# A change to a kernel

A Trainium2 kernel in raw Bass. Each change is traced through the code before it is run; then its result is given, and at the end why.

## The inputs

From the reference program:

~~~python
D_MODEL = 1024
BATCH = 1
SEQ = 1024
DEPTH = 2
CHUNK = 64
HEAD_DIM = 64
A_Q_HEADS = 8
A_KV_HEADS = 2
A_WINDOW = 128
A_WINDOW_CHUNKS = A_WINDOW // CHUNK
B_HEADS = 8
SB_BLOCK = 128
C_HEADS = 16
C_LEFT_CHUNKS = 8
C_REL_CLIP = 256
C_REL_SIZE = (CHUNK - 1) + C_REL_CLIP + 1
T5_BUCKETS = 32
T5_MAX_DIST = 128
N_GROUPS = 4
EXPERTS_PER_GROUP = 8
N_EXPERTS = N_GROUPS * EXPERTS_PER_GROUP
D_EXPERT = 512
MOE_TOP_K = 2
MOE_BLOCK = 128
DEEPNORM_ALPHA = (2 * DEPTH) ** 0.25
DEEPNORM_BETA = (8 * DEPTH) ** -0.25
LN_EPS = 1e-5
NEG_INF = -1e30
N_EVEN = (DEPTH + 1) // 2
N_ODD = DEPTH // 2
A_Q_W = A_Q_HEADS * HEAD_DIM
A_KV_W = A_KV_HEADS * HEAD_DIM
B_W = B_HEADS * HEAD_DIM
AB_SPLIT_SIZES = (A_Q_W, A_KV_W, A_KV_W, B_W, B_W, B_W)
AB_IN = sum(AB_SPLIT_SIZES)
AB_OUT = A_Q_W + B_W
C_W = C_HEADS * HEAD_DIM
kernel_name = "hybrid_swa_stickbreak_chunkattn_hmoe"
_drawn_inputs = setup_inputs
def setup_inputs(seed: int = 0) -> dict:
    key = jax.random.key(seed)
    ks = jax.random.split(key, 18)
    f32 = jnp.float32
    nrm = lambda k, shape, sc: jax.random.normal(k, shape, f32) * sc
    return {
        "x": nrm(ks[0], (BATCH, SEQ, D_MODEL), 1.0),
        "ab_w_in": nrm(ks[1], (N_EVEN, D_MODEL, AB_IN), D_MODEL ** -0.5),
        "ab_w_out": nrm(ks[2], (N_EVEN, AB_OUT, D_MODEL), AB_OUT ** -0.5 * DEEPNORM_BETA),
        "ab_sinks": nrm(ks[3], (N_EVEN, A_Q_HEADS), 0.5),
        "t5_bias": nrm(ks[4], (T5_BUCKETS, A_Q_HEADS), 0.5),
        "c_w_in": nrm(ks[5], (N_ODD, D_MODEL, 3 * C_W), D_MODEL ** -0.5),
        "c_w_out": nrm(ks[6], (N_ODD, C_W, D_MODEL), C_W ** -0.5 * DEEPNORM_BETA),
        "c_rel_bias": nrm(ks[7], (N_ODD, C_HEADS, C_REL_SIZE), 0.5),
        "ln_gain": 1.0 + nrm(ks[8], (DEPTH, 2, D_MODEL), 0.02),
        "ln_bias": nrm(ks[9], (DEPTH, 2, D_MODEL), 0.02),
        "moe_w_group": nrm(ks[10], (DEPTH, D_MODEL, N_GROUPS), D_MODEL ** -0.5),
        "moe_b_group": nrm(ks[11], (DEPTH, N_GROUPS), 0.01),
        "moe_w_router": nrm(ks[12], (DEPTH, N_GROUPS, D_MODEL, EXPERTS_PER_GROUP), D_MODEL ** -0.5),
        "moe_b_router": nrm(ks[13], (DEPTH, N_GROUPS, EXPERTS_PER_GROUP), 0.01),
        "moe_w_gate": nrm(ks[14], (DEPTH, N_EXPERTS, D_MODEL, D_EXPERT), D_MODEL ** -0.5),
        "moe_w_up": nrm(ks[15], (DEPTH, N_EXPERTS, D_MODEL, D_EXPERT), D_MODEL ** -0.5),
        "moe_w_down": nrm(ks[16], (DEPTH, N_EXPERTS, D_EXPERT, D_MODEL), D_EXPERT ** -0.5 * DEEPNORM_BETA),
    }
def setup_inputs(seed=0):
    import zlib
    import numpy as np
    out = dict(_drawn_inputs(seed))
    spreads = {}
    factors = {'ab_sinks': 25.416,
     'c_rel_bias': 2.957,
     'moe_b_group': 17.033,
     'moe_b_router': 7.258,
     't5_bias': 2.956}
    for name, (base, spread) in spreads.items():
        noise = np.random.default_rng([zlib.crc32(name.encode()), seed]).standard_normal(out[name].shape)
        drawn = base * np.exp(spread * noise) if base else spread * noise
        out[name] = jnp.asarray(drawn.astype(out[name].dtype))
    for name, factor in factors.items():
        out[name] = (out[name] * factor).astype(out[name].dtype)
    return out
~~~

## The kernel

This version passes the check below. Parts that the changes do not touch are left out, as marked.

~~~python
import math
from contextlib import ExitStack
import numpy as np
import concourse.bass as bass
import concourse.mybir as mybir
F32 = mybir.dt.float32
F32R = mybir.dt.float32r
BF16 = mybir.dt.bfloat16
I32 = mybir.dt.int32
ALU = mybir.AluOpType
ACT = mybir.ActivationFunctionType
AX = mybir.AxisListType
P = 128
SEQ = 1024
D = 1024
TILES = SEQ // P
CH = D // P
DH = 64
BANK = 512
CHUNK = 64
ALPHA = 4 ** 0.25
LN_EPS = 1e-5
NEG = -1e30
GROUPS, PER_GROUP = 4, 8
EXPERTS = GROUPS * PER_GROUP
FF = 512
FCH = FF // P
PAIRS = 2 * SEQ
EXTRA = PAIRS // P - 1
# ... lines 30 to 32 left out
SLOT_W = 4096
KB = 256
AT_X_HI, AT_X_LO, AT_ROWS, AT_WORK = 0, 32, 64, 96
AT_GATE = 185
# ... lines 37 to 59 left out
class Layer:
    def __init__(self, pairs, first, fills):
# ... lines 62 to 72 left out
        halves = [(i, g) for g in range(2) for i in first]
# ... lines 74 to 91 left out
        count = 0
# ... lines 93 to 102 left out
    def at(self, s):
# ... lines 104 to 108 left out
    def before(self, n):
# ... lines 110 to 131 left out
class Chain:
    def __init__(self, eng, sem, base=0):
        self.eng, self.sem, self.base, self.n = eng, sem, base, 0
    def link(self, ins):
        self.n += 1
        ins.then_inc(self.sem, 1)
        self.eng.wait_ge(self.sem, self.base + self.n)
def build(nc, x, ab_w_in, ab_w_out, ab_sinks, t5_bias, c_w_in, c_w_out, c_rel_bias, ln_gain, ln_bias,
          moe_w_group, moe_b_group, moe_w_router, moe_b_router, moe_w_gate, moe_w_up, moe_w_down, out):
    ctx = ExitStack()
    with ctx:
# ... lines 143 to 172 left out
        def place(kb, elements, dt=F32):
            names[0] += 1
            assert kb * 1024 + elements * (2 if dt == BF16 else 4) <= ARENA_KB * 1024
            return nc.alloc_sbuf_tensor_at(f"arena_{names[0]}", [P, elements], dt, offset=arena0 + int(kb * 1024))[:]
# ... lines 177 to 188 left out
        phase_sems = []
        def sems(*names):
            made = [nc.alloc_semaphore(n) for n in names]
            phase_sems.extend(made)
            return made
        def lasting_sems(*names):
            return [ctx.enter_context(nc.semaphore(n)) for n in names]
        def prime(pool, made):
            for m in made:
                pool.sem_inc(m, 1)
# ... lines 199 to 204 left out
        lines_a_out, lines_c_out, passed = lasting_sems("lines_a_out", "lines_c_out", "passed")
# ... lines 206 to 208 left out
        raw_in_of = [lasting_sems(*[f"raw_{m}_{layer}" for m in range(3)]) for layer in range(2)]
# ... lines 210 to 222 left out
        out_in = lasting_sems(*[f"out_in{c}" for c in range(CH)])
# ... lines 224 to 238 left out
        def split_lo(eng, tile, src, high):
            return eng.tensor_tensor(tile, src, high.bitcast(F32), ALU.subtract)
# ... lines 241 to 244 left out
        class Load:
            def __init__(self):
# ... lines 247 to 249 left out
                x_in = sems(*[f"x_in{t}" for t in range(TILES)])
# ... lines 251 to 337 left out
                def tensor(pe, project):
# ... lines 339 to 357 left out
                    pe.wait_ge(lo_kept, 2 * TILES)
                self.half_ready = lambda pe: pe.wait_ge(lo_kept, TILES)
                self.sync, self.gpsimd, self.scalar, self.vector, self.tensor = sync, gpsimd, scalar, vector, tensor
        def attention(layer, lead):
# ... lines 362 to 367 left out
            WK = AT_WORK
            w_hi = [place(WK + 89 + 8 * b, CH * P, F32R) for b in range(2)] + [place(WK + 16, CH * P, F32R)]
            w_lo = [place(WK + 93 + 8 * b, CH * P, F32R) for b in range(2)] + [place(WK + 24, CH * P, F32R)]
# ... lines 371 to 416 left out
            raw_in = raw_in_of[layer]
            B_TURN, B_PROJ, B_OUT = 4, 6, 7
            def need(eng, sem, n):
                if n > 0:
                    eng.wait_ge(sem, n)
# ... lines 422 to 440 left out
            def _(sp):
# ... lines 442 to 454 left out
                for n in range(len(plan.pairs)):
                    for at, i in enumerate(plan.fills[n]):
                        sp.wait_ge(lo_ready, i if plan.slot[i - 1] == plan.slot[i] else 1)
# ... lines 458 to 464 left out
            def _(pe):
                def project(i, g, part):
                    steps = ((w_hi[w_slot(i)], x_hi), (w_hi[w_slot(i)], x_lo), (w_lo[w_slot(i)], x_hi))
                    for a in range(12 * part, 12 * part + 12):
                        k, c = a // CH, a % CH
                        if a == 0:
                            need(pe, proj_kept, plan.nth[i, g] - (1 if i < plan.first else 0))
                            pe.wait_ge(hi_ready, i + 1)
                            if i == 0 and g == 0:
                                lead.half_ready(pe)
                        if k == 2 and c == 0:
                            pe.wait_ge(lo_ready, i + 1)
# ... lines 477 to 481 left out
                def scores(s):
# ... lines 483 to 490 left out
                    for a, w in places[0][1]:
                        for k, (qs, ks) in enumerate(((q_hi, k_hi), (q_lo, k_hi), (q_hi, k_lo))):
                            for h in range(2):
                                own = slice(DH * h, DH * (h + 1))
                                at = places[h][0] + a
# ... lines 496 to 555 left out
            def keep_turned(eng, copy, s, h, what):
# ... lines 557 to 560 left out
                copy(probs_t[s % 2][h][:, a:b], bank(B_TURN + h)[:, 0:b - a]).then_inc(t_copied[h], 1)
            def free_for(eng, i):
# ... lines 563 to 567 left out
                elif job.m == K and plan.before(n) is not None:
                    for h in range(2):
                        eng.wait_ge(s_ready[h], TILES * (plan.before(n) + 1))
            @block.scalar
            def _(act):
                def split_w(i):
                    act.wait_ge(raw_in[plan.slot[i]], plan.landed[i])
                    if i >= plan.first:
                        act.wait_ge(proj_done, plan.nth[i - 2, 1] + 1)
                    act.copy(w_hi[w_slot(i)], w_raw[plan.slot[i]]).then_inc(hi_ready, 1)
                def keep_half(i, g):
                    job = plan.jobs[i]
                    b, kv = job.pair.n % 2, job.pair.kv
                    cols = half_cols(g)
# ... lines 582 to 584 left out
                    if job.m == Q:
                        act.mul(q_hi[b][:, cols], job_bank(i, g), DH ** -0.5).then_inc(hi_kept, 1)
                    elif job.m == K:
                        act.copy(k_hi[kv][:, cols], job_bank(i, g)).then_inc(hi_kept, 1)
                    if g == 1 and plan.first <= i + 2 < len(plan.jobs):
                        split_w(i + 2)
                def keep_values(s, h):
                    pair, _ = plan.at(s)
                    act.wait_ge(t_ready[h], plan.group[s]["values"] + 1)
                    if plan.before(pair.n) is not None:
                        act.wait_ge(o_ready, TILES * (plan.before(pair.n) + 1))
                    act.copy(v_r[pair.kv][:, half_cols(h)], bank(B_TURN + h)).then_inc(t_copied[h], 1)
# ... lines 597 to 640 left out
            def _(dve):
                chain = Chain(dve, dve_seq)
                def split_w(i):
                    dve.wait_ge(hi_ready, i + 1)
                    split_lo(dve, w_lo[w_slot(i)], w_raw[plan.slot[i]], w_hi[w_slot(i)]).then_inc(lo_ready, 1)
                def keep_half(i, g):
                    job = plan.jobs[i]
                    b, kv = job.pair.n % 2, job.pair.kv
                    cols = half_cols(g)
# ... lines 650 to 653 left out
                    if job.m == Q:
                        dve.scalar_tensor_tensor(out=q_lo[b][:, cols], in0=job_bank(i, g), scalar=DH ** -0.5,
                                                 in1=q_hi[b][:, cols].bitcast(F32), op0=ALU.mult, op1=ALU.subtract
                                                 ).then_inc(proj_kept, 1)
                    elif job.m == K:
                        split_lo(dve, k_lo[kv][:, cols], job_bank(i, g), k_hi[kv][:, cols]).then_inc(proj_kept, 1)
                    else:
                        old = [n for m, n in plan.index if m == V and n < job.pair.n]
                        if old:
                            for h in range(2):
                                dve.wait_ge(t_ready[h], plan.group[TILES * max(old)]["values"] + 1)
                        dve.tensor_copy(v_t[:, cols], job_bank(i, g)).then_inc(proj_kept, 1)
                    if g == 1 and plan.first <= i + 2 < len(plan.jobs):
                        split_w(i + 2)
                def lower(s, h):
                    pair, t = plan.at(s)
# ... lines 670 to 685 left out
                def scale(s):
                    pair, t = plan.at(s)
                    for h in range(2):
                        dve.wait_ge(e_ready[h], s + 1)
                        ins = dve.reciprocal(recip[s % 2][h], rowsum[s % 2][h])
                    chain.link(ins)
# ... lines 692 to 694 left out
                def product(s, h):
                    pair, t = plan.at(s)
# ... lines 697 to 707 left out
                def keep_y(s):
                    pair, t = plan.at(s)
                    dve.wait_ge(o_ready, s + 1)
                    dve.tensor_copy(y_of(layer, pair.n)[:, half_cols(t // 4)], bank(B_OUT)).then_inc(y_kept, 1)
                def begin(s):
                    for h in range(2):
                        if plan.at(s)[0].soft:
# ... lines 715 to 724 left out
                if plan.at(0)[0].soft:
                    scale(0)
                for s in range(plan.steps):
                    pair, t = plan.at(s)
# ... lines 729 to 732 left out
                    if s + 1 < plan.steps and plan.at(s + 1)[0].soft:
# ... lines 734 to 743 left out
            def _(pool):
                lead.gpsimd(pool)
                chain = Chain(pool, pool_seq)
                for n in range(n_soft):
                    pool.wait_ge(bias_in[n % 2], 32 * (n // 2 + 1))
                    first = CHUNK if n_a else 0
                    for h in range(2):
# ... lines 751 to 753 left out
                        ins = pool.memset(bias[n % 2][h][CHUNK:P, width - first - CHUNK:width], NEG)
                    ins.then_inc(bias_ready, 1)
                if has_b:
                    pool.wait_ge(lo_ready, 3)
# ... lines 758 to 764 left out
                    for h in range(2):
                        ins = pool.memset(left[h][:, SEQ:SEQ + 1], 1.0)
                    ins.then_inc(consts_ready, 1)
                    pool.wait_ge(consts_ready, 1)
                    for s in range(soft_steps, plan.steps):
                        pair, t = plan.at(s)
# ... lines 771 to 802 left out
        AT_W_HI, AT_W_LO = AT_WORK + 12, AT_WORK + 44
        class MixerOut:
            def __init__(self, layer, moe):
                self.layer, self.moe = layer, moe
                n = f"_m{layer}"
                w_hi = place(AT_W_HI, CH * D, F32R).rearrange("p (c n) -> p c n", c=CH)
                w_lo = place(AT_W_LO, CH * D, F32R).rearrange("p (c n) -> p c n", c=CH)
                x_t = place(AT_WORK, D)
                gain_bias = place(AT_WORK + 4, 2 * D).rearrange("p (k n) -> p k n", k=2)
                (x_in, par_in, gain_in, yh_kept, yl_kept, wh_ready, wl_ready, mix_ready, added, var_ready, root_ready,
                 normed, x_turned, x_kept, x1_out, log_ready, log_kept, chain_sem, chosen_sent, rank_ready, ones_sent,
                 list_done, slots_ready, exp_sent, exp_done, count_done, extra_sent, extra_done, extras_ready) = sems(
                     *[s + n for s in (
                         "x_in", "par_in", "gain_in", "yh_kept", "yl_kept", "wh_ready", "wl_ready", "mix_ready", "added",
                         "var_ready", "root_ready", "normed", "x_turned", "x_kept", "x1_out", "log_ready",
                         "log_kept", "chain", "chosen_sent", "rank_ready", "ones_sent", "list_done", "slots_ready",
                         "exp_sent", "exp_done", "count_done", "extra_sent", "extra_done", "extras_ready")])
                self.x1_out, self.slots_ready, self.extras_ready = x1_out, slots_ready, extras_ready
                x_src = x[0] if layer == 0 else x2_dram
                N_PAR = 7
                T, G, E = TILES, GROUPS, EXPERTS
                most = 2 * max(len(group) for group in ROUTE_GROUPS)
                pen = Pen(AT_ROUTE)
                gmax, gkey, m1, m2, gap, gate, near = [pen(T) for _ in range(7)]
                gexp = pen(T * G).rearrange("p (t g) -> p t g", t=T)
# ... lines 828 to 836 left out
                assert pen.kb <= 184.5
                one = place(AT_CHOICE, ENTRIES * E, BF16).rearrange("p (f e) -> p f e", f=ENTRIES)
                rank = place(AT_CHOICE + 1, ENTRIES)
                count_row = place(AT_CHOICE + 1.25, E)
                pen = Pen(AT_GATE)
# ... lines 842 to 847 left out
                assert pen.kb <= AT_GATE + 16
# ... lines 849 to 851 left out
                def sync(sp):
# ... lines 853 to 872 left out
                    for k, src in enumerate((ln_gain, ln_bias)):
                        sp.dma_start(gain_bias[:, k, :], src[layer, 0:1, :].to_broadcast([P, D])
                                     ).then_inc(gain_in, 16)
                    sp.wait_ge(wl_ready, CH)
                    moe.fetch(sp, 0, 0)
                    for t in range(T):
                        sp.wait_ge(normed, t + 1)
                        sp.dma_start(x1_dram[t * P:(t + 1) * P, :], rows_all[:, t, :]).then_inc(x1_out, 16)
                    sp.wait_ge(mix_ready, T)
                def tensor(pe):
                    def router(t):
# ... lines 884 to 888 left out
                        mm.then_inc(x_turned, 1)
                    def route_logits(t):
# ... lines 891 to 898 left out
                        mm.then_inc(log_ready, 1)
                    def ranks(g):
# ... lines 901 to 903 left out
                        for i, t in enumerate(ROUTE_GROUPS[g]):
                            cols = rank_bank(g)[:, i * E:(i + 1) * E]
                            mm = pe.matmul(cols, before_bf[:], chosen[:, t, :], start=True, stop=(t == 0))
                            if t > 0:
                                mm = pe.matmul(cols, ones_bf[:], so_far[:, t, :], start=False, stop=True)
# ... lines 909 to 916 left out
                    def product(t, half, c, k, **more):
                        ys, w = ((x_hi, w_hi), (x_lo, w_hi), (x_hi, w_lo))[k]
# ... lines 919 to 975 left out
                def scalar(act):
                    for c in range(CH):
                        split_hi(act, x_hi[:, c, :], y_of(layer, c)).then_inc(yh_kept, 1)
                        act.wait_ge(out_in[c], out_landed[layer][c])
                        split_hi(act, w_hi[:, c, :], out_slots[c]).then_inc(wh_ready, 1)
                    def keep_turned(t):
                        act.wait_ge(x_turned, t + 1)
                        if t >= 1:
                            act.wait_ge(log_ready, t)
                        act.copy(x_t, bank(B_TURN, 2)).then_inc(x_kept, 1)
# ... lines 986 to 1000 left out
                def vector(dve):
                    chain = Chain(dve, chain_sem)
                    L = chain.link
                    for c in range(CH):
                        dve.wait_ge(yh_kept, c + 1)
                        split_lo(dve, x_lo[:, c, :], y_of(layer, c), x_hi[:, c, :]).then_inc(yl_kept, 1)
                        dve.wait_ge(wh_ready, c + 1)
                        split_lo(dve, w_lo[:, c, :], out_slots[c], w_hi[:, c, :]).then_inc(wl_ready, 1)
# ... lines 1009 to 1025 left out
                    def keep_logits(t):
                        dve.wait_ge(log_ready, t + 1)
                        dve.tensor_tensor(logits[:, t, :], bank(B_LOG)[:, 0:G + E], b_route[:], ALU.add
                                          ).then_inc(log_kept, 1)
                    def choose(g):
# ... lines 1031 to 1055 left out
                        for i in range(nt):
                            ins = dve.tensor_tensor(se[:, i, :].rearrange("p (g e) -> p g e", g=G),
                                                    logits[:, t0 + i, G:G + E].rearrange("p (g e) -> p g e", g=G),
                                                    gn[:, i, :].unsqueeze(2).to_broadcast([P, G, PER_GROUP]), ALU.add)
                        L(ins)
                        ones = [one[:, f0 + k * nt:f0 + (k + 1) * nt, :] for k in range(2)]
                        for k, top in enumerate((m1[:, ts], m2[:, ts])):
# ... lines 1063 to 1071 left out
                        ins = dve.tensor_tensor(chosen[:, ts, :], ones[0], ones[1], ALU.add)
                        for t in group[:-1]:
                            L(ins)
                            ins = dve.tensor_tensor(so_far[:, t + 1, :], so_far[:, t, :], chosen[:, t, :], ALU.add)
                        ins.then_inc(chosen_sent, 1)
                        dve.wait_ge(chosen_sent, g + 1)
                        t = group[-1]
                        ins = dve.tensor_tensor(so_far[:, t + 1, :], so_far[:, t, :], chosen[:, t, :], ALU.add)
                        if g == len(ROUTE_GROUPS) - 1:
                            ins.then_inc(chosen_sent, 1)
                        else:
                            L(ins)
# ... lines 1084 to 1200 left out
                def gpsimd(pool):
                    moe.prime(pool)
# ... lines 1203 to 1206 left out
                self.list_extras = list_extras
        ln_pars = place(176, 2 * D).rearrange("p (k n) -> p k n", k=2)
        ln_in = lasting_sems("ln_in")[0]
        class Moe:
            def __init__(self, layer):
                self.layer = layer
                self.n = f"_e{layer}"
                self.raw_in = [lasting_sems(f"raw{w}l{self.n}", f"raw{w}r{self.n}") for w in range(3)]
                names = ("hi0", "hi1", "hi2", "lo0", "lo1", "lo2", "gate_done", "up_done", "down_done",
                         "xt_ready", "xh_kept", "xl_kept", "act_ready", "h_ready",
                         "ht_ready", "hh_kept", "hl_kept", "y_act", "y_dve", "rows_ready", "res_free")
                extra_names = ("x_raw", "x_hi_w", "x_w", "x_idx", "x_row", "x_turn", "x_colh", "x_cols", "x_up",
                               "x_act", "x_h", "x_ht", "x_hth", "x_htl", "x_down", "x_y")
                self.sems = [nc.alloc_semaphore(s + self.n) for s in names]
# ... lines 1221 to 1242 stand in the diff
                 xh_kept, xl_kept, act_ready, h_ready, ht_ready, hh_kept, hl_kept, y_act, y_dve, rows_ready,
                 res_free) = self.sems
                (x_raw, x_hi_w, x_w, x_idx, x_row, x_turn, x_colh, x_cols, x_up, x_act, x_h, x_ht, x_hth, x_htl,
                 x_down, x_y) = self.extra_sems
                phase_sems.extend(self.sems + self.extra_sems)
                rows_in0, rows_in1, y_out0, y_out1, x_rows_in, x_out, rows_sent = sems(
                    *[s + n for s in ("rows_in0", "rows_in1", "y_out0", "y_out1", "x_rows", "x_out", "rows_sent")])
                hi_ready, lo_ready, used = (hi0, hi1, hi2), (lo0, lo1, lo2), (gate_done, up_done, down_done)
                rows_in, y_out = (rows_in0, rows_in1), (y_out0, y_out1)
                GATE, UP, DOWN = 0, 1, 2
                B_GATE, B_UP, B_XT, B_HT, B_Y = (0, 1), 2, 3, 5, 6
                pen = Pen(128)
                w_hi, w_lo = self.w_hi, self.w_lo
                rows = [pen(D) for _ in range(2)]
                c_hi = [pen(D, F32R) for _ in range(2)]
                c_lo = [pen(D, F32R) for _ in range(2)]
                res = [pen(D) for _ in range(2)]
                act_g, hid = pen(FF), pen(FF)
                h_hi, h_lo = pen(FF, F32R), pen(FF, F32R)
                token, row = [pen(8)[:, 0:1].bitcast(I32) for _ in range(2)]
                assert pen.kb <= AT_GATE - 12
                HALF = SLOT_W // 2
                def each(step):
                    for e in range(EXPERTS):
                        step(e, e // 2, e % 2, e == EXPERTS - 1)
                def extra_blocks(eng, body):
                    count = eng.value_load(plan[0:1, EXTRA:EXTRA + 1], min_val=0, max_val=EXTRA)
                    with eng.If(count > 0):
                        with eng.Fori(0, EXTRA) as j:
                            with eng.If(j < count):
                                body(j)
                    return count
                def has_gate(e):
                    return e < EXPERTS
                def column(block, k):
# ... lines 1278 to 1293 stand in the diff
                            for c in range(FCH):
                                mm = pe.matmul(bank(B_Y + s), hs[:, c * P:(c + 1) * P],
                                               ws[:, c * D + s * BANK:c * D + (s + 1) * BANK],
                                               start=(k == 0 and c == 0), stop=(k == 2 and c == FCH - 1),
                                               skip_group_check=True)
                    return mm
                def turn_rows(pe, b):
                    for g in range(2):
                        mm = transpose_group(pe, bank(B_XT + g), rows[b], 4 * g, 4, CH)
                    return mm
                block = open_block()
# ... lines 1305 to 1338 stand in the diff
                @block.gpsimd
                def _(pool):
                    def gather(b, token, sem):
                        pool.indirect_dma_start(out=rows[b], out_offset=None, in_=x1_dram,
                                                in_offset=bass.IndirectOffsetOnAxis(ap=token, axis=0),
                                                bounds_check=SEQ - 1, oob_is_err=False).then_inc(sem, 16)
                    def scatter(b, row, sem):
                        pool.indirect_dma_start(out=o_dram, out_offset=bass.IndirectOffsetOnAxis(ap=row, axis=0),
                                                in_=res[b], in_offset=None,
                                                bounds_check=PAIRS - 1, oob_is_err=False).then_inc(sem, 16)
                    before.gpsimd(pool)
                    for b in range(2):
                        ins = pool.memset(rows[b], 0.0)
                    ins.then_inc(rows_ready, 1)
                    pool.wait_ge(before.x1_out, 16 * TILES)
                    pool.wait_ge(before.slots_ready, 1)
# ... lines 1355 to 1369 left out
                    for e in range(EXPERTS):
                        if e + 3 < EXPERTS:
                            ahead(e + 3)
                        send(e)
                    def more(j):
                        pool.tensor_copy(row, column(j + EXPERTS, 1)).then_inc(x_row, 1)
                        pool.wait_ge(x_row, 1 + j + 1)
                        pool.tensor_copy(token, column(j + EXPERTS, 0)).then_inc(x_idx, 1)
# ... lines 1378 to 1385 left out
                    pool.wait_ge(before.extras_ready, 1)
# ... lines 1387 to 1389 left out
                def _(pe):
# ... lines 1391 to 1394 left out
                    def gate(e, b, mid=None):
                        def wait_hi():
                            pe.wait_ge(hi_ready[GATE], 1 + 2 * (e + 1))
                            pe.wait_ge(xl_kept, 1 + e + 1)
                        def wait_lo():
                            if mid:
                                mid()
                            pe.wait_ge(lo_ready[GATE], 1 + 2 * (e + 1))
                        mm_in(pe, GATE, b, B_GATE[b], wait_hi, wait_lo).then_inc(gate_done, 1)
                    before.tensor(pe)
# ... lines 1405 to 1407 left out
                    def step(e, i, b, last):
                        if not last:
                            turn(e + 1, i + b, 1 - b)
                        def up_hi():
                            pe.wait_ge(hi_ready[UP], 1 + 2 * (e + 1))
                            pe.wait_ge(h_ready, 1 + e)
                        mm_in(pe, UP, b, B_UP, up_hi,
                              lambda: pe.wait_ge(lo_ready[UP], 1 + 2 * (e + 1))).then_inc(up_done, 1)
# ... lines 1416 to 1422 left out
                            gate(e + 1, 1 - b, turn_hidden)
                        def down_hi():
                            pe.wait_ge(hl_kept, 1 + e + 1)
# ... lines 1426 to 1432 stand in the diff
                    def more(j):
                        pe.wait_ge(x_rows_in, 16 * (j + 1))
                        pe.wait_ge(xl_kept, 1 + EXPERTS)
                        turn_rows(pe, 0).then_inc(x_turn, 1)
                        pe.wait_ge(x_cols, 1 + j + 1)
                        pe.wait_ge(x_w, 1 + j + 1)
                        mm_in(pe, GATE, 0, B_GATE[0], lambda: None, lambda: None)
                        mm_in(pe, UP, 0, B_UP, lambda: None, lambda: None).then_inc(x_up, 1)
                        pe.wait_ge(x_h, 1 + j + 1)
# ... lines 1442 to 1448 stand in the diff
                    pe.wait_ge(before.extras_ready, 1)
                    extra_blocks(pe, more)
                @block.scalar
                def _(act):
                    def split(w, e):
                        act.wait_ge(used[w], 1 + e)
# ... lines 1455 to 1461 stand in the diff
                    before.exponentials(act)
                    act.wait_ge(before.x1_out, 16 * TILES)
                    act.wait_ge(xt_ready, 1 + 1)
                    act.copy(c_hi[0], bank(B_XT, 2)).then_inc(xh_kept, 1)
                    split(GATE, 1)
                    def step(e, i, b, last):
# ... lines 1468 to 1470 left out
                        if not last:
                            act.wait_ge(up_done, 1 + e)
                            act.wait_ge(xt_ready, 1 + e + 2)
                            act.copy(c_hi[1 - b], bank(B_XT, 2)).then_inc(xh_kept, 1)
                        split(DOWN, e)
                        if not last:
                            split(UP, e + 1)
                        act.wait_ge(ht_ready, 1 + e + 1)
                        act.wait_ge(down_done, 1 + e)
                        act.copy(h_hi, bank(B_HT)).then_inc(hh_kept, 1)
                        if has_gate(e + 2):
                            split(GATE, e + 2)
                        act.wait_ge(down_done, 1 + e + 1)
                        act.wait_ge(res_free, e + 1)
                        act.copy(res[b][:, 0:BANK], bank(B_Y)).then_inc(y_act, 1)
                    each(step)
                    def more(j):
                        for w in range(3):
# ... lines 1489 to 1495 stand in the diff
                        act.activation(act_g, bank(B_GATE[0]), ACT.Silu).then_inc(x_act, 1)
                        act.wait_ge(x_ht, 1 + j + 1)
                        act.copy(h_hi, bank(B_HT)).then_inc(x_hth, 1)
                    act.wait_ge(down_done, 1 + EXPERTS)
                    act.wait_ge(before.extras_ready, 1)
                    extra_blocks(act, more)
                @block.vector
                def _(dve):
# ... lines 1504 to 1510 stand in the diff
                            split_half(w, e, s)
                    def keep_cols(e, b):
                        dve.wait_ge(xh_kept, 1 + e + 1)
                        split_lo(dve, c_lo[b], bank(B_XT, 2), c_hi[b]).then_inc(xl_kept, 1)
                    before.vector(dve)
                    dve.wait_ge(before.x1_out, 16 * TILES)
                    split(GATE, 0)
                    split(UP, 0)
                    before.pair_weights(dve)
                    keep_cols(0, 0)
                    split(GATE, 1)
                    def step(e, i, b, last):
                        if not last:
                            keep_cols(e + 1, 1 - b)
                        split(DOWN, e)
# ... lines 1526 to 1529 left out
                        if not last:
                            split_half(UP, e + 1, 0)
                        dve.wait_ge(hh_kept, 1 + e + 1)
                        split_lo(dve, h_lo, bank(B_HT), h_hi).then_inc(hl_kept, 1)
                        if not last:
                            split_half(UP, e + 1, 1)
                        if has_gate(e + 2):
                            split(GATE, e + 2)
                        elif not last:
                            before.plan_extras(dve)
                        else:
                            before.mark_extras(dve)
                        dve.wait_ge(down_done, 1 + e + 1)
                        dve.wait_ge(res_free, e + 1)
                        dve.tensor_copy(res[b][:, BANK:2 * BANK], bank(B_Y + 1)).then_inc(y_dve, 1)
                    each(step)
# ... lines 1546 to 1552 stand in the diff
                        dve.wait_ge(x_act, 1 + j + 1)
                        dve.tensor_tensor(hid, act_g, bank(B_UP), ALU.mult).then_inc(x_h, 1)
                        dve.wait_ge(x_hth, 1 + j + 1)
                        split_lo(dve, h_lo, bank(B_HT), h_hi).then_inc(x_htl, 1)
                        dve.wait_ge(x_down, 1 + j + 1)
                        dve.tensor_copy(res[0], bank(B_Y, 2)).then_inc(x_y, 1)
                    before.keep_extras(dve)
                    dve.wait_ge(y_out[0], 8 * EXPERTS)
                    extra_blocks(dve, more)
        rows_in = lasting_sems(*[f"sum_rows{b}" for b in range(4)])
        class Combine:
            def __init__(self, layer):
                self.layer, self.last = layer, layer == 1
                self.firsts = [place(AT_WORK + kb, D) for kb in (44, 62, 70, 32)]
                self.seconds = [place(AT_WORK + kb, D) for kb in (48, 66, 74, 40)]
                self.rows = [place(AT_ROWS + 4 * t, D) for t in range(TILES)]
# ... lines 1569 to 1578 left out
            def begin(self):
# ... lines 1580 to 1589 left out
                def sync(sp):
                    for t in range(2, TILES):
# ... lines 1592 to 1597 left out
                    for t in range(TILES):
                        sp.wait_ge(shifted, t + 1)
                        sp.dma_start(dst[t * P:(t + 1) * P, :], rows[t]).then_inc(out_done, 16)
                    sp.wait_ge(out_done, 16 * TILES)
                def gpsimd(pool):
                    pool.wait_ge(ln_in, 32 * (layer + 1))
                    for t in range(TILES):
# ... lines 1605 to 1625 left out
                def scalar(act, split_w=None, keep_half=None):
# ... lines 1627 to 1631 left out
                    for t in range(TILES):
                        if t + 1 < TILES:
# ... lines 1634 to 1640 left out
                    act_norm(act, TILES - 1)
# ... lines 1642 to 1647 left out
                def vector(dve, split_w=None, keep_half=None):
                    chain = Chain(dve, chain_sem)
                    def keep_tile(t):
                        for g in (2 * t, 2 * t + 1):
                            dve.wait_ge(hi_kept, g + 1)
                            split_lo(dve, cols_of(x_lo, g % 2, g // 2), by_chunk(g % 2),
                                     cols_of(x_hi, g % 2, g // 2)).then_inc(lo_kept, 1)
                    for t in range(TILES):
# ... lines 1656 to 1663 left out
                    norm_scale(dve, TILES - 1, chain, root_ready, scale_ready)
# ... lines 1665 to 1671 left out
                def tensor(pe, project):
# ... lines 1673 to 1689 left out
                    pe.wait_ge(lo_kept, 2 * TILES)
                self.half_ready = lambda pe: pe.wait_ge(lo_kept, TILES)
# ... lines 1692 to 1708 left out
        def phase(f, *a):
# ... lines 1710 to 1713 left out
            past_sems.extend(phase_sems)
            phase_sems.clear()
# ... lines 1716 to 1738 left out
~~~

## The check

Each version is built for the chip and then run in the instruction-level simulator with its race detector on. The run must end, and the outputs must be finite and agree with the reference within bounds. A version can fail by a data race, a semaphore race, a deadlock, NaN or inf, wrong values, a read of memory that it has not written, or a refusal by the build. The simulator fills memory that was never written with NaN and refuses most reads of bytes that still belong to an earlier tile. The race detector takes semaphore waits and drains, with what follows from them, as order. Queue order serves between TensorE's matmuls and transposes, except in the row-tile case below; on another engine it does not order a compute instruction's write after an earlier compute instruction's read, whatever the distance. It also counts as data races, when nothing orders them, two engines on one PSUM bank and 32-partition quadrant, reads included; two matmuls from different row tiles of one tiling mode into one bank and quadrant; and two Pool instructions in which different Q7 cores both read or both write the same 16 partitions, the cores being counted from each operand's start partition. A wait on an engine's compute instruction covers its earlier compute instructions. Most reads of SBUF or PSUM bytes last written under another tensor's name are refused, padding included.

## Change 1, to the kernel above

~~~diff
--- before.py
+++ after.py
@@ -1221,22 +1221,26 @@
                 self.extra_sems = [nc.alloc_semaphore(s + self.n) for s in extra_names]
                 for halves in self.raw_in:
                     prime(nc.gpsimd, halves)
-                self.raw = [place(AT_GATE, SLOT_W), place(0, SLOT_W), place(16, SLOT_W)]
+                at = [(AT_GATE, 80), (0, 96), (16, 112)]
+                self.raw = [[place(kb, SLOT_W) for kb in two] for two in at]
+                self.w_lo = [[place(kb, SLOT_W, F32R) for kb in two] for two in at]
                 self.w_hi = [place(32 + 16 * w, SLOT_W, F32R) for w in range(3)]
-                self.w_lo = [place(80 + 16 * w, SLOT_W, F32R) for w in range(3)]
                 self.src = [moe_w_gate[layer].rearrange("e (p c) f -> e p (c f)", c=CH),
                             moe_w_up[layer].rearrange("e (p c) f -> e p (c f)", c=CH),
                             moe_w_down[layer].rearrange("e (p c) n -> e p (c n)", c=FCH)]
             def prime(self, pool):
                 res_free = self.sems[-1]
                 prime(pool, self.sems + self.extra_sems + [res_free])
-            def fetch_half(self, sp, e, w, s, sem=None):
+            def fetch_half(self, sp, e, w, s, b, sem=None):
                 cols = slice(s * SLOT_W // 2, (s + 1) * SLOT_W // 2)
-                sp.dma_start(self.raw[w][:, cols], self.src[w][bass.ds(e, 1), :, cols].rearrange("o p n -> (o p) n")
+                sp.dma_start(self.raw[w][b][:, cols], self.src[w][bass.ds(e, 1), :, cols].rearrange("o p n -> (o p) n")
                              ).then_inc(sem if sem is not None else self.raw_in[w][s], 16)
-            def fetch(self, sp, e, w, sem=None):
+            def fetch(self, sp, e, w):
                 for s in range(2):
-                    self.fetch_half(sp, e, w, s, sem)
+                    self.fetch_half(sp, e, w, s, e % 2)
+            def fetch_extra(self, sp, e, w, sem):
+                for s in range(2):
+                    self.fetch_half(sp, e, w, s, 0, sem)
             def run(self, before, combine):
                 n = self.n
                 (hi0, hi1, hi2, lo0, lo1, lo2, gate_done, up_done, down_done, xt_ready,
@@ -1278,16 +1282,16 @@
                     return slot_rows[:, bass.ds(block, 1), k:k + 1].rearrange("p o k -> p (o k)")
                 def mm_in(pe, w, b, o, wait_hi, wait_lo):
                     wait_hi()
-                    for k, (cs, ws) in enumerate(((c_hi[b], w_hi[w]), (c_lo[b], w_hi[w]), (c_hi[b], w_lo[w]))):
+                    for k, (cs, ws) in enumerate(((c_hi[b], w_hi[w]), (c_lo[b], w_hi[w]), (c_hi[b], w_lo[w][b]))):
                         if k == 2:
                             wait_lo()
                         for c in range(CH):
                             mm = pe.matmul(bank(o), cs[:, c * P:(c + 1) * P], ws[:, c * FF:(c + 1) * FF],
                                            start=(k == 0 and c == 0), stop=(k == 2 and c == CH - 1))
                     return mm
-                def mm_down(pe, wait_hi, wait_lo):
+                def mm_down(pe, b, wait_hi, wait_lo):
                     wait_hi()
-                    for k, (hs, ws) in enumerate(((h_hi, w_hi[DOWN]), (h_lo, w_hi[DOWN]), (h_hi, w_lo[DOWN]))):
+                    for k, (hs, ws) in enumerate(((h_hi, w_hi[DOWN]), (h_lo, w_hi[DOWN]), (h_hi, w_lo[DOWN][b]))):
                         if k == 2:
                             wait_lo()
                         for s in range(2):
@@ -1305,34 +1309,35 @@
                 @block.sync
                 def _(sp):
                     before.sync(sp)
-                    for w in (1, 2):
-                        self.fetch(sp, 0, w)
-                    sp.wait_ge(lo_ready[GATE], 1 + 2)
+                    self.fetch(sp, 0, UP)
+                    sp.wait_ge(before.x1_out, 16 * TILES)
                     self.fetch(sp, 1, GATE)
+                    self.fetch(sp, 0, DOWN)
+                    self.fetch(sp, 1, UP)
                     def refill(w, e):
-                        for s in range(2):
-                            sp.wait_ge(lo_ready[w], 1 + 2 * (e - 1) + s + 1)
-                            self.fetch_half(sp, e, w, s)
-                    for e in range(EXPERTS - 2):
-                        refill(UP, e + 1)
-                        refill(GATE, e + 2)
-                        refill(DOWN, e + 1)
-                    refill(UP, EXPERTS - 1)
-                    refill(DOWN, EXPERTS - 1)
+                        sp.wait_ge(used[w], 1 + e - 1)
+                        self.fetch(sp, e, w)
+                    refill(GATE, 2)
+                    self.fetch(sp, 1, DOWN)
+                    for e in range(2, EXPERTS):
+                        refill(UP, e)
+                        if has_gate(e + 1):
+                            refill(GATE, e + 1)
+                        refill(DOWN, e)
                     for k, src in enumerate((ln_gain, ln_bias)):
                         sp.dma_start(ln_pars[:, k, :], src[self.layer, 1:2, :].to_broadcast([P, D])
                                      ).then_inc(ln_in, 16)
                     def more(j):
                         e = sp.value_load(plan[0:1, bass.ds(j, 1)], min_val=0, max_val=EXPERTS - 1)
-                        sp.wait_ge(x_w, 1 + j)
+                        sp.wait_ge(x_down, 1 + j)
                         settle(sp)
                         for w in range(3):
-                            self.fetch(sp, e, w, x_raw)
+                            self.fetch_extra(sp, e, w, x_raw)
                     for w in range(3):
-                        sp.wait_ge(lo_ready[w], 1 + 2 * EXPERTS)
+                        sp.wait_ge(used[w], 1 + EXPERTS)
                     sp.wait_ge(before.extras_ready, 1)
                     count = extra_blocks(sp, more)
-                    sp.wait_ge(x_w, 1 + count)
+                    sp.wait_ge(x_down, 1 + count)
                     settle(sp)
                     sp.wait_ge(rows_sent, 1)
                     combine.first_rows(sp)
@@ -1426,7 +1431,7 @@
                             pe.wait_ge(hi_ready[DOWN], 1 + 2 * (e + 1))
                             pe.wait_ge(y_act, 1 + e)
                             pe.wait_ge(y_dve, 1 + e)
-                        mm_down(pe, down_hi, lambda: pe.wait_ge(lo_ready[DOWN], 1 + 2 * (e + 1))
+                        mm_down(pe, b, down_hi, lambda: pe.wait_ge(lo_ready[DOWN], 1 + 2 * (e + 1))
                                 ).then_inc(down_done, 1)
                     each(step)
                     before.list_extras(pe)
@@ -1442,7 +1447,7 @@
                         transpose_group(pe, bank(B_HT), hid, 0, FCH, FCH).then_inc(x_ht, 1)
                         pe.wait_ge(x_htl, 1 + j + 1)
                         pe.wait_ge(x_y, 1 + j)
-                        mm_down(pe, lambda: None, lambda: None).then_inc(x_down, 1)
+                        mm_down(pe, 0, lambda: None, lambda: None).then_inc(x_down, 1)
                     pe.wait_ge(h_ready, 1 + EXPERTS)
                     pe.wait_ge(y_act, 1 + EXPERTS)
                     pe.wait_ge(y_dve, 1 + EXPERTS)
@@ -1455,7 +1460,7 @@
                         for s in range(2):
                             act.wait_ge(self.raw_in[w][s], 1 + 16 * (e + 1))
                             cols = slice(s * HALF, (s + 1) * HALF)
-                            act.copy(w_hi[w][:, cols], self.raw[w][:, cols]).then_inc(hi_ready[w], 1)
+                            act.copy(w_hi[w][:, cols], self.raw[w][e % 2][:, cols]).then_inc(hi_ready[w], 1)
                     before.scalar(act)
                     split(GATE, 0)
                     split(UP, 0)
@@ -1489,7 +1494,7 @@
                             if w == 0:
                                 act.wait_ge(x_raw, 1 + 96 * (j + 1))
                                 act.wait_ge(x_down, 1 + j)
-                            act.copy(w_hi[w], self.raw[w]).then_inc(x_hi_w, 1)
+                            act.copy(w_hi[w], self.raw[w][0]).then_inc(x_hi_w, 1)
                         act.wait_ge(x_turn, 1 + j + 1)
                         act.copy(c_hi[0], bank(B_XT, 2)).then_inc(x_colh, 1)
                         act.wait_ge(x_up, 1 + j + 1)
@@ -1504,7 +1509,7 @@
                     def split_half(w, e, s):
                         cols = slice(s * HALF, (s + 1) * HALF)
                         dve.wait_ge(hi_ready[w], 1 + 2 * e + s + 1)
-                        split_lo(dve, w_lo[w][:, cols], self.raw[w][:, cols], w_hi[w][:, cols]
+                        split_lo(dve, w_lo[w][e % 2][:, cols], self.raw[w][e % 2][:, cols], w_hi[w][:, cols]
                                  ).then_inc(lo_ready[w], 1)
                     def split(w, e):
                         for s in range(2):
@@ -1546,7 +1551,7 @@
                     def more(j):
                         for w in range(3):
                             dve.wait_ge(x_hi_w, 1 + 3 * j + w + 1)
-                            ins = split_lo(dve, w_lo[w], self.raw[w], w_hi[w])
+                            ins = split_lo(dve, w_lo[w][0], self.raw[w][0], w_hi[w])
                         ins.then_inc(x_w, 1)
                         dve.wait_ge(x_colh, 1 + j + 1)
                         split_lo(dve, c_lo[0], bank(B_XT, 2), c_hi[0]).then_inc(x_cols, 1)
~~~

### Trace

1. Hunks in order.
 - Placement: `raw[w]` and `w_lo[w]` become pairs at the same KiB: GATE (185, 80), UP (0, 96), DOWN (16, 112). `w_hi` stays at 32/48/64.
 - `fetch_half` and `fetch` index `raw[w][b]` with b = e % 2. `fetch_extra` uses buffer 0 and `x_raw`. The semaphore stays `raw_in[w][s]`.
 - `mm_in` and `mm_down` read `w_lo[w][b]`.
 - Sync: new initial fetch order, a wait on `before.x1_out`, refills behind `used[w]`, and extras behind `x_down`.
 - ScalarE and VectorE splits use `[e % 2]`, and extras use `[0]`.

2. Space. A slot is 4096 × 4 = 16 KiB. The second buffers cover 80–96, 96–112 and 112–128, exactly the old `w_lo` ranges. `Pen(128)` begins after them and 185 + 16 = 201 was already used. No growth.

3. Is in-place splitting legal? DMA writes `raw`, ScalarE reads `raw` into `w_hi`, and `split_lo` reads `raw` and `w_hi` and writes `w_lo` at the same addresses, element on element. The read comes under `raw`, the name that DMA last wrote; PE reads the bytes afterwards under `w_lo`, written by VectorE. `tensor_tensor` with two SBUF inputs has no 2-port mode, so the halves are not reordered by the engine. Both inputs start at partition 0. `hi_ready` orders ScalarE's read before the overwrite. Names and operands are sound.

4. Is a refill ordered after the last PE read of `w_lo`? `refill(w, e)` waits `used[w] >= 1 + e - 1` = e. With a primed 1, that is e - 1 matmul groups finished, experts 0 to e-2. For e = 2 it is expert 0, the previous owner of buffer 0. For e = 17 it is expert 15, buffer 1. For e = 31 it is expert 29. The buffer count closes.

5. Does the refill order hang? `refill(GATE, 2)` needs gate(0), which needs GATE 0 and the first token rows, both available. `refill(UP, 2)` needs up(0) and UP 0 is fetched. `refill(DOWN, 2)` needs down(0), and DOWN 0 is fetched before. GATE 3 needs gate(1), and GATE 1 is fetched. In the last trip e = 31, `has_gate(32)` is false and only UP and DOWN remain. No cycle.

6. Extras: the initial sync wait is `used[w] >= 33`, all 32 groups. In `more(j)`, `x_down >= 1 + j` covers block j-1's down matmuls, which follow its gate and up matmuls on PE, so `w_lo[w][0]` is free. All six half-fetches give 96 on `x_raw`, and ScalarE waits the full `1 + 96 * (j + 1)`. That count is met only when all have landed. At step 30 `plan_extras` may use the AT_GATE range, now gate 30's low part; the preceding `hh_kept >= 32` follows expert 30's hidden product and so its gate matmuls. Closed.

7. Semaphores of ordinary fetches. The old sync queue waited for `lo_ready` of a half before fetching the next expert into it. `lo_ready` follows `hi_ready`, which follows ScalarE's wait on `raw_in`. So at most one DMA was outstanding per `raw_in[w][s]`, and the preceding wait had been passed before the next increment. Does any line keep that now?

8. UP, first trips. `self.fetch(sp, 0, UP)` puts one DMA on `raw_in[UP][0]` and one on `raw_in[UP][1]`. Then come `sp.wait_ge(before.x1_out, 16 * TILES)`, GATE 1, DOWN 0 and `self.fetch(sp, 1, UP)`. The last puts another 16 on each of the same two semaphores. The x1 wait counts stores of `rows_all` and says nothing about UP 0. ScalarE's `act.wait_ge(self.raw_in[w][s], 1 + 16 * (e + 1))` for e = 0 asks for 17 from a primed 1. Seven engine completions of UP 0 and nine of UP 1 also give 17. The Trainium skill, on DMA, warns of this: completion is not FIFO per issuing engine, and two DMAs in flight on one semaphore can fill a count before the first has landed. Separate data buffers do not separate the counts.

9. GATE, first trips. Expert 0 is fetched inside `MixerOut.sync`, and expert 1 follows the x1 wait. ScalarE reaches its 17 wait after `before.scalar(act)`, and nothing printed makes sync wait for that. The increment of GATE 1 is not ordered after the wait for GATE 0.

10. Middle and last trips. `refill(UP, 17)` waits only for up(15). Expert 16's UP fetch may be in flight and ScalarE's wait for 1 + 272 = 273 is still open, while expert 17 increments toward 289. At e = 31, up(29) is finished but UP 30's wait may be open. DOWN behaves alike: `self.fetch(sp, 1, DOWN)` follows only gate(0), not a DOWN 0 split. The fault recurs throughout.

11. Early memory use. GATE 1 lands on 80–96, where `rows_all` tiles lie; the x1 wait covers the stores of them. UP 1 lands on 96–112, which contains `x_t` at 96–100. ScalarE writes `x_t` after `x_turned`, and PE reads it up to the last `log_ready`. Sync has waited `mix_ready` and `x1_out`, neither of which follows the last logits. The old VectorE writes here came after `before.vector`, which includes `keep_logits`. The router's waits are left out, but tile 7's store needs only `normed`, so this looks like a write over a live `x_t`: a possible data race. DOWN 1 at 112–128 follows gate(0), hence the mixer, and closes.

12. Weighing. Addresses, counts and in-place splits mostly hold. The shared `raw_in` counters fail on the printed lines alone, from the first GATE and UP fetches and in every later trip. The `x_t` overwrite is a strong second candidate and partly depends on unseen lines. The forecast is a semaphore race on `raw_in`, with a data race on `x_t` as the nearest alternative.

Verdict before the run: it fails with a semaphore race (chance of passing: 5 in 100).

### Result

The version failed with a semaphore race.

~~~text
SemaphoreRace: SP (I-5644) increments semaphore 167:raw0l_e0 from 17 to 33 and is not ordered after Activation (I-10514)'s wait for it >= 17, which can be met by SP (I-5622) (incremented it to 17) and also by this update: on hardware the wait may pass after either.
~~~

## Trying a fix

Steps 8 to 10 found it: `raw0l_e0` is `raw_in[GATE][0]`; SP's I-5622 (1 to 17) is expert 0, I-5644 (17 to 33) expert 1, and Activation's I-10514 waits for 17. Here the counts can be made to follow the buffers. Step 11's early overwrite is mended too, by waiting for `before.slots_ready`.

~~~diff
--- before.py
+++ after.py
@@ -1235,5 +1235,5 @@
                 cols = slice(s * SLOT_W // 2, (s + 1) * SLOT_W // 2)
                 sp.dma_start(self.raw[w][b][:, cols], self.src[w][bass.ds(e, 1), :, cols].rearrange("o p n -> (o p) n")
-                             ).then_inc(sem if sem is not None else self.raw_in[w][s], 16)
+                             ).then_inc(sem if sem is not None else self.raw_in[w][b], 16)
             def fetch(self, sp, e, w):
                 for s in range(2):
@@ -1312,4 +1312,5 @@
                     self.fetch(sp, 0, UP)
                     sp.wait_ge(before.x1_out, 16 * TILES)
+                    sp.wait_ge(before.slots_ready, 1)
                     self.fetch(sp, 1, GATE)
                     self.fetch(sp, 0, DOWN)
@@ -1459,5 +1460,5 @@
                         act.wait_ge(used[w], 1 + e)
                         for s in range(2):
-                            act.wait_ge(self.raw_in[w][s], 1 + 16 * (e + 1))
+                            act.wait_ge(self.raw_in[w][e % 2], 1 + 32 * (e // 2 + 1))
                             cols = slice(s * HALF, (s + 1) * HALF)
                             act.copy(w_hi[w][:, cols], self.raw[w][e % 2][:, cols]).then_inc(hi_ready[w], 1)
~~~

Each of the two semaphores now serves one buffer: both halves of an expert add 32, and ScalarE waits for all of it. The next increment there is expert e + 2, behind `used[w]`, hence behind that wait. No semaphore is added. `slots_ready` likely follows the last logits and so the reads of `x_t` and `rows_all`; `Moe` needs only GATE 0 and UP 0 until then. The remaining risk is a hidden fault in left-out lines that use the second buffers' bytes. Chance of passing: 80 in 100.

The patched version passed the check.

The run confirms that with per-buffer counts the reported race is gone; it was not run on a chip. The patch cures it. Both halves must now land before ScalarE copies the left one; a semaphore per buffer and half would keep that overlap. The `slots_ready` wait is untested alone and rests on left-out lines: "Step 11's early overwrite" was only suspected. DOWN 0, at 16 KiB, need not stand behind that wait.

## Why change 1 failed

Change 1 dropped `sp.wait_ge(lo_ready[GATE], 1 + 2)` and the per-half `lo_ready` waits in `refill`; these had put each next increment after ScalarE's wait.

The message turns on this rule: an increment that a wait for at least a count did not count, but that could also meet it in place of a counted one, must be ordered after that wait, or after the increments that the wait counted. Expert 1's increment is ordered after neither. The Trainium skill, on DMA, reports stale reads with two DMAs in flight on one semaphore, so on a chip ScalarE could copy weights that had not landed where two such fetches are in flight together, as UP 0 and UP 1 can be.

The trace in hindsight. The forecast was right, by the right cause; step 9 names the reported pair and step 7 what used to protect it. Step 8 errs: "Seven engine completions of UP 0 and nine of UP 1". The increments are strongly ordered per SDMA engine, so with both 128-partition DMAs on the same 16 engines, UP 1 cannot have posted more than UP 0; 1 + 8 + 8 = 17 is possible. The race stands. Step 11 rested on left-out lines for `rows_all` and the router, and weighed only the stores of those rows, not the router's likely reads. The patched version waits for `before.slots_ready` ahead of GATE 1 and UP 1. No run shows a data race on `x_t` or `rows_all` in the failing version, so that part of the forecast stays open.

To carry over. When a wait ahead of a DMA is loosened, as here with a second buffer, check that each semaphore's next increment still follows the consumer's wait for the previous one, or the increments that this wait counted. Separate data slots do not separate a shared count.
